# Hybrid layer kernel: reordered start of the timeline with its weight preparation, and a chunk-inverse recurrence that updates the transposed copy without retransposing each level

A Trainium2 kernel in raw Bass, reviewed for correctness before it was run.

## The reference

~~~python
import jax, jax.numpy as jnp
from jax import lax
import numpy as np
D_MODEL = 1024
BATCH = 1
SEQ = 512
DEPTH = 1
GDN_H = 4
GDN_DK = 128
GDN_DV = 128
GDN_W = GDN_H * GDN_DV
CONV_W = 4
CHUNK = 64
SB_H = 4
SB_D = 128
SB_W = SB_H * SB_D
Q_BLOCK = 128
MEM_H = 4
MEM_D = 128
MEM_W = MEM_H * MEM_D
N_MEM = 256
N_BRANCH = 3
D_FF = 4 * D_MODEL
EPS = 1e-6
IN_SIZES = (3 * GDN_W, GDN_W, GDN_H, GDN_H, 3 * SB_W, MEM_W, N_BRANCH * D_MODEL)
D_IN = sum(IN_SIZES)
kernel_name = "hybrid_gdn_stickbreak_memxattn_gated_merge"
def rms_norm(x, g):
    xf = x.astype(jnp.float32)
    y = xf * lax.rsqrt(jnp.mean(xf * xf, axis=-1, keepdims=True) + EPS)
    return (y * g.astype(jnp.float32)).astype(x.dtype)
def l2norm(x):
    return x * lax.rsqrt(jnp.sum(x * x, axis=-1, keepdims=True) + EPS)
def causal_dwconv(x, w):
    c = x.shape[-1]
    return lax.conv_general_dilated(
        x, w[:, None, :].astype(x.dtype), window_strides=(1,),
        padding=[(w.shape[0] - 1, 0)], dimension_numbers=("NWC", "WIO", "NWC"),
        feature_group_count=c)
def gated_delta_rule_chunked(q, k, v, g, beta):
    b, s, h, dk = q.shape
    dv = v.shape[-1]
    n = s // CHUNK
    def to_chunks(t):
        return jnp.moveaxis(t.reshape(b, n, CHUNK, h, *t.shape[3:]), 3, 1)
    qc, kc, vc, gc, bc = (to_chunks(t) for t in (q, k, v, g, beta))
    gc = jnp.cumsum(gc, axis=-1)
    idx = jnp.arange(CHUNK)
    causal = idx[:, None] >= idx[None, :]
    strict = idx[:, None] > idx[None, :]
    decay = jnp.exp(jnp.where(causal, gc[..., :, None] - gc[..., None, :], -jnp.inf))
    kb = kc * bc[..., None]
    vb = vc * bc[..., None]
    lower = jnp.where(strict, jnp.einsum("bhncd,bhnsd->bhncs", kb, kc) * decay, 0.0)
    eye = jnp.eye(CHUNK, dtype=jnp.float32)
    t_inv = lax.linalg.triangular_solve(eye + lower, jnp.broadcast_to(eye, lower.shape),
                                        left_side=True, lower=True, unit_diagonal=True)
    u = jnp.einsum("bhncs,bhnsv->bhncv", t_inv, vb)
    w = jnp.einsum("bhncs,bhnsk->bhnck", t_inv, kb * jnp.exp(gc)[..., None])
    a_qk = jnp.where(causal, jnp.einsum("bhncd,bhnsd->bhncs", qc, kc) * decay, 0.0)
    q_dec = qc * jnp.exp(gc)[..., None]
    k_dec = kc * jnp.exp(gc[..., -1:] - gc)[..., None]
    g_last = jnp.exp(gc[..., -1])
    xs = tuple(jnp.moveaxis(t, 2, 0) for t in (u, w, a_qk, q_dec, k_dec, g_last))
    def step(state, inp):
        u_i, w_i, a_i, qd_i, kd_i, gl_i = inp
        v_new = u_i - jnp.einsum("bhck,bhkv->bhcv", w_i, state)
        o_i = (jnp.einsum("bhck,bhkv->bhcv", qd_i, state)
               + jnp.einsum("bhcs,bhsv->bhcv", a_i, v_new))
        state = state * gl_i[..., None, None] + jnp.einsum("bhck,bhcv->bhkv", kd_i, v_new)
        return state, o_i
    s0 = jnp.zeros((b, h, dk, dv), jnp.float32)
    _, o = lax.scan(step, s0, xs)
    o = jnp.moveaxis(jnp.moveaxis(o, 0, 2), 1, 3)
    return o.reshape(b, s, h, dv)
def stick_breaking_attention(q, k, v):
    s = q.shape[2]
    scale = q.shape[-1] ** -0.5
    outs = []
    for blk in range(s // Q_BLOCK):
        q0 = blk * Q_BLOCK
        kl = q0 + Q_BLOCK
        z = jnp.einsum("bhqd,bhkd->bhqk", q[:, :, q0:kl], k[:, :, :kl]) * scale
        mask = jnp.arange(kl)[None, :] < (q0 + jnp.arange(Q_BLOCK))[:, None]
        log_1mb = jnp.where(mask, jax.nn.log_sigmoid(-z), 0.0)
        between = lax.cumsum(log_1mb, axis=3, reverse=True) - log_1mb
        att = jnp.where(mask, jnp.exp(jax.nn.log_sigmoid(z) + between), 0.0)
        outs.append(jnp.einsum("bhqk,bhkd->bhqd", att, v[:, :, :kl]))
    return jnp.concatenate(outs, axis=2)
def setup_inputs(seed: int = 0) -> dict:
    key = jax.random.key(seed)
    ks = jax.random.split(key, 24)
    f32 = jnp.float32
    nrm = lambda k, shape, scale: jax.random.normal(k, shape, f32) * scale
    gain = lambda k, n: 1.0 + 0.02 * jax.random.normal(k, (DEPTH, n), f32)
    dt = jnp.exp(jax.random.uniform(ks[5], (DEPTH, GDN_H), f32, np.log(1e-3), np.log(1e-1)))
    return {
        "x": nrm(ks[0], (BATCH, SEQ, D_MODEL), 1.0),
        "mem": nrm(ks[1], (BATCH, N_MEM, D_MODEL), 1.0),
        "norm1_g": gain(ks[2], D_MODEL),
        "w_in": nrm(ks[3], (DEPTH, D_MODEL, D_IN), D_MODEL ** -0.5),
        "conv_w": nrm(ks[4], (DEPTH, CONV_W, 3 * GDN_W), CONV_W ** -0.5),
        "a_log": jnp.log(jax.random.uniform(ks[6], (DEPTH, GDN_H), f32, 1.0, 16.0)),
        "dt_bias": jnp.log(jnp.expm1(dt)),
        "gdn_norm_g": gain(ks[7], GDN_DV),
        "sb_q_norm_g": gain(ks[8], SB_D),
        "sb_k_norm_g": gain(ks[9], SB_D),
        "mem_norm_g": gain(ks[10], D_MODEL),
        "w_mem_kv": nrm(ks[11], (DEPTH, D_MODEL, 2 * MEM_W), D_MODEL ** -0.5),
        "mem_q_norm_g": gain(ks[12], MEM_D),
        "mem_k_norm_g": gain(ks[13], MEM_D),
        "w_br_gdn": nrm(ks[14], (DEPTH, GDN_W, D_MODEL), GDN_W ** -0.5),
        "w_br_sb": nrm(ks[15], (DEPTH, SB_W, D_MODEL), SB_W ** -0.5),
        "w_br_mem": nrm(ks[16], (DEPTH, MEM_W, D_MODEL), MEM_W ** -0.5),
        "w_o": nrm(ks[17], (DEPTH, D_MODEL, D_MODEL), D_MODEL ** -0.5),
        "norm2_g": gain(ks[18], D_MODEL),
        "w_up": nrm(ks[19], (DEPTH, D_MODEL, D_FF), D_MODEL ** -0.5),
        "w_down": nrm(ks[20], (DEPTH, D_FF, D_MODEL), D_FF ** -0.5),
    }
def reference(x, mem, norm1_g, w_in, conv_w, a_log, dt_bias, gdn_norm_g, sb_q_norm_g, sb_k_norm_g,
              mem_norm_g, w_mem_kv, mem_q_norm_g, mem_k_norm_g, w_br_gdn, w_br_sb, w_br_mem, w_o,
              norm2_g, w_up, w_down):
    b, s, _ = x.shape
    f32 = jnp.float32
    splits = np.cumsum(IN_SIZES)[:-1].tolist()
    for l in range(DEPTH):
        h = rms_norm(x, norm1_g[l])
        proj = h @ w_in[l]
        gdn_qkv, gdn_z, gdn_a, gdn_b, sb_qkv, mem_q, gate_logits = jnp.split(proj, splits, axis=-1)
        gdn_qkv = jax.nn.silu(causal_dwconv(gdn_qkv, conv_w[l])).astype(f32)
        gq, gk, gv = jnp.split(gdn_qkv, 3, axis=-1)
        gq = l2norm(gq.reshape(b, s, GDN_H, GDN_DK)) * (GDN_DK ** -0.5)
        gk = l2norm(gk.reshape(b, s, GDN_H, GDN_DK))
        gv = gv.reshape(b, s, GDN_H, GDN_DV)
        beta = jax.nn.sigmoid(gdn_b.astype(f32))
        g = -jnp.exp(a_log[l].astype(f32)) * jax.nn.softplus(gdn_a.astype(f32) + dt_bias[l].astype(f32))
        o_gdn = gated_delta_rule_chunked(gq, gk, gv, g, beta)
        o_gdn = rms_norm(o_gdn, gdn_norm_g[l]) * jax.nn.silu(gdn_z.astype(f32).reshape(b, s, GDN_H, GDN_DV))
        y_gdn = o_gdn.reshape(b, s, GDN_W).astype(x.dtype) @ w_br_gdn[l]
        sq, sk, sv = jnp.split(sb_qkv, 3, axis=-1)
        sq = rms_norm(sq.reshape(b, s, SB_H, SB_D), sb_q_norm_g[l])
        sk = rms_norm(sk.reshape(b, s, SB_H, SB_D), sb_k_norm_g[l])
        sv = sv.reshape(b, s, SB_H, SB_D)
        to_bhsd = lambda t: jnp.transpose(t, (0, 2, 1, 3)).astype(f32)
        o_sb = stick_breaking_attention(to_bhsd(sq), to_bhsd(sk), to_bhsd(sv))
        y_sb = jnp.transpose(o_sb, (0, 2, 1, 3)).reshape(b, s, SB_W).astype(x.dtype) @ w_br_sb[l]
        kv = rms_norm(mem, mem_norm_g[l]) @ w_mem_kv[l]
        km, vm = jnp.split(kv, 2, axis=-1)
        km = rms_norm(km.reshape(b, N_MEM, MEM_H, MEM_D), mem_k_norm_g[l]).astype(f32)
        vm = vm.reshape(b, N_MEM, MEM_H, MEM_D).astype(f32)
        qm = rms_norm(mem_q.reshape(b, s, MEM_H, MEM_D), mem_q_norm_g[l]).astype(f32)
        p = jax.nn.softmax(jnp.einsum("bshd,bmhd->bhsm", qm, km) * (MEM_D ** -0.5), axis=-1)
        o_mem = jnp.einsum("bhsm,bmhd->bshd", p, vm).reshape(b, s, MEM_W).astype(x.dtype)
        y_mem = o_mem @ w_br_mem[l]
        g_gdn, g_sb, g_mem = jnp.split(jax.nn.sigmoid(gate_logits), N_BRANCH, axis=-1)
        mix = g_gdn * y_gdn + g_sb * y_sb + g_mem * y_mem
        x = x + mix @ w_o[l]
        h2 = rms_norm(x, norm2_g[l])
        x = x + jnp.square(jax.nn.relu(h2 @ w_up[l])) @ w_down[l]
    return x
_drawn_inputs = setup_inputs
def setup_inputs(seed=0):
    import zlib
    import numpy as np
    out = dict(_drawn_inputs(seed))
    spreads = {}
    factors = {'norm1_g': 4.036,
     'gdn_norm_g': 21.83,
     'sb_q_norm_g': 32.046,
     'sb_k_norm_g': 27.096,
     'mem_norm_g': 8.0,
     'mem_q_norm_g': 8.0,
     'mem_k_norm_g': 8.0,
     'norm2_g': 12.304}
    for name, (base, spread) in spreads.items():
        noise = np.random.default_rng([zlib.crc32(name.encode()), seed]).standard_normal(out[name].shape)
        drawn = base * np.exp(spread * noise) if base else spread * noise
        out[name] = __import__('jax').numpy.asarray(drawn.astype(out[name].dtype))
    for name, factor in factors.items():
        out[name] = (out[name] * factor).astype(out[name].dtype)
    return out
~~~

## The kernel before

This version passed the check below.

Parts that the change does not touch are left out, as marked.

~~~python
import numpy as np
import concourse.bass as bass
from concourse import mybir
from contextlib import ExitStack
def hybrid_layer_kernel(nc, x, mem, norm1_g, w_in, conv_w, a_log, dt_bias, gdn_norm_g, sb_q_norm_g,
                        sb_k_norm_g, mem_norm_g, w_mem_kv, mem_q_norm_g, mem_k_norm_g, w_br_gdn,
                        w_br_sb, w_br_mem, w_o, norm2_g, w_up, w_down, out):
    F32, F32R, I32 = mybir.dt.float32, mybir.dt.float32r, mybir.dt.int32
    ALU, ACT, AX = mybir.AluOpType, mybir.ActivationFunctionType, mybir.AxisListType
    P = 128
    SEQ, D = x.shape[1], x.shape[2]
    N_MEM = mem.shape[1]
    H, DH, CHUNK = 4, 128, 64
    HW = H * DH
    EPS = 1e-6
    TT, KT = SEQ // P, D // P
    MT = N_MEM // P
    FF = w_up.shape[2]
    KU = 2
    KH = 4
    SLOTS = 4
    UW = 512
    QUARTERS = FF // D
    SCALE = float(DH) ** -0.5
    MASKED = -1e30
    CONV = conv_w.shape[1]
    C_GDN, C_Z = 0, 3 * HW
    C_AB = C_Z + HW
    C_SB = C_AB + 2 * H
    C_MEMQ = C_SB + 3 * HW
    C_GATE = C_MEMQ + HW
# ... lines 32 to 37 left out
    UNITS = []
    def stage(name, i, w, col, act, kts, tiles, kind="tok", bank0=0, kt0=(0, 0), width=UW, ku=KU):
        for n, k in enumerate(range(0, kts, ku)):
            UNITS.append(dict(stage=name, i=i, src=w[:, k:k + ku, col:col + width], act=act[k // KH], kt0=kt0[k // KH] + k % KH,
                              first=n == 0, last=k + ku == kts, kind=kind,
                              outs=[(bank0 + j, j) for j in range(tiles)]))
# ... lines 44 to 53 left out
    GATE_OF = (1, 2, 0)
# ... lines 55 to 62 left out
    NU = len(UNITS)
    PIECES, BANK_USES = [], [0] * TT
    order = [(u, n) for n in range(TT) for u in range(2)]
    order += [(u, n) for u in range(2, NU) for n in range(len(UNITS[u]["outs"]))]
    for u, n in order:
        unit = UNITS[u]
        bank, j = unit["outs"][n]
        BANK_USES[bank] += unit["first"]
        ahead = {0: [-1, 0], 1: [], 2: [1, 2]}.get(u, [u]) if n == 0 else []
        PIECES.append(dict(unit=u, bank=bank, j=j, opens_unit=n == 0, use=BANK_USES[bank], done=len(PIECES) + 1,
                           ahead=ahead))
        unit["done"] = len(PIECES)
    EMPTIED = {(UNITS[p["unit"]]["stage"], UNITS[p["unit"]]["i"], p["j"]): (p["bank"], p["use"]) for p in PIECES}
    GU = KT // KU
    LOOP_GROUPS = 4
    LOOP_UNITS = LOOP_GROUPS * GU
    LOOP_PIECES = LOOP_UNITS * TT
    TIMELINE = []
    placed = [0]
    def pieces_of(stage_name, i):
        return [n for n, p in enumerate(PIECES)
                if (UNITS[p["unit"]]["stage"], UNITS[p["unit"]]["i"]) == (stage_name, i)]
    limit = [min(pieces_of("branch", 4))]
    def dense(n):
        n = max(0, min(n, limit[0] - placed[0]))
        placed[0] += n
        if n:
            TIMELINE.append(("dense", n))
    def dense_to(stage_name, i=0):
        dense(max(pieces_of(stage_name, i)) + 1 - placed[0])
    def step(name, *i):
        TIMELINE.append((name, *i))
    step("norm_squares", 0, 2)
    step("norm", 0, 1)
    step("norm", 1, 2)
    step("params", 0)
    step("norm_T", 0)
    step("norm_squares", 2, TT)
    step("norm", 2, TT)
    step("norm_T", 1)
    dense(2)
    step("norm_T", 2)
    dense(2)
    step("norm_T", 3)
    dense(2 * TT)
    step("params", 1)
    step("norm_squares", TT, TT + MT)
    step("norm", TT, TT + MT)
    dense(3)
    for i in range(TT, TT + MT):
        step("norm_T", i)
        dense(2)
    heads = 0
    dense_to("sbq")
    for name, tiles, then in (("sbq", TT, "sbk"), ("sbk", TT, "sbv"), ("memq", TT, "memk"), ("memk", MT, "memv")):
        dense_to(name)
        dense(4 if name == "memk" else 6)
        for _ in range(tiles):
            step("heads_T", heads)
            dense(1 if then.startswith("mem") else 2)
            heads += 1
        dense_to(then)
    dense_to("memv")
    for h in range(H):
        step("sb_scores", h)
        dense(5)
        if h == 2:
            step("silu", 0)
        elif h == 3:
            step("silu", 1)
        step("sb_suffix", h)
        dense(4)
        step("sb_out", h)
        dense(2)
    dense_to("conv", 2)
    dense_to("ab")
    step("qk_squares")
    dense(2)
    step("decay_logits")
    dense(3)
    step("decay_sums")
    step("silu", 2)
    dense(1)
    step("qk_sums")
    step("mem_scores", 0)
    dense(2)
    step("qk_norms")
    for h in range(H):
        if h + 1 < H:
            step("mem_scores", h + 1)
        dense(2)
        step("mem_T", h)
        dense(3)
        step("mem_out", h)
    LEVELS = [2, 4, 8, 16, 32]
    tile_steps = [(1, "gdn_gram"), (1, "gdn_out"), (5, "inv_T", 0), (1, "inv_X", 0), (1, "gdn_oT"), (1.5, "inv_P", 0)]
    for lv in range(1, len(LEVELS)):
        tile_steps += [(1, "inv_T", lv), (1, "inv_X", lv)]
        if lv == 1:
            tile_steps.append((0, "gdn_kT"))
        if lv == 2:
            tile_steps.append((0, "gdn_vT"))
        tile_steps.append((1, "inv_P", lv))
    tile_steps += [(1, "gdn_uw"), (1.25, "gdn_read", 0), (1, "gdn_update", 0), (1.25, "gdn_read", 1),
                   (1, "gdn_update", 1)]
    after = [(1, "gdn_out", TT - 1), (2, "gdn_oT", TT - 2), (5, "gdn_oT", TT - 1)]
    start, paced = placed[0], 0
    total = sum(TT * s[0] for s in tile_steps) + sum(s[0] for s in after) + 1
    def fill(weight):
        nonlocal paced
        paced += weight
        dense(start + int((limit[0] - start) * paced / total + 1e-6) - placed[0])
    for t in range(TT):
        for weight, name, *i in tile_steps:
            fill(weight)
            if name == "gdn_out":
                if t:
                    step("gdn_out", t - 1)
            elif name == "gdn_oT":
                if t == 2:
                    assert placed[0] > max(pieces_of("branch", 1))
                if t > 1:
                    step("gdn_oT", t - 2)
            else:
                step(name, t, *i)
    for weight, *last_steps in after:
        fill(weight)
        step(*last_steps)
    limit[0] = len(PIECES)
    dense_to("branch", 4)
    dense(2)
    step("mix_split", 0)
    dense_to("branch", 5)
    dense(2)
    step("mix_split", 1)
    dense_to("wo", 0)
    for t in range(TT):
        dense(3)
        step("x1_T", 0, t)
    dense_to("wo", 1)
    for t in range(TT):
        step("x1_T", 1, t)
        step("x1_norm", t)
    assert placed[0] == len(PIECES)
    ctx = ExitStack()
    with ctx:
        def sb(name, shape, dt=F32):
            return ctx.enter_context(nc.sbuf_tensor(name, shape, dt))
        w_raw = sb("w_raw", [P, SLOTS, KU * UW])
        w_hi = sb("w_hi", [P, SLOTS, KU * UW], F32R)
        w_lo = sb("w_lo", [P, SLOTS, KU * UW], F32R)
        act_A = sb("act_A", [P, 2, KT, SEQ], F32R)
        act_B = sb("act_B", [P, 2, KT, SEQ], F32R)
        ACTS = {"A": act_A, "B": act_B}
        MIX, MLP_IN, MIDDLE = ((act_B, KH), (act_A, 0)), ((act_A, KH), (act_B, 0)), ((act_A, 0), (act_B, KH))
# ... lines 218 to 239 left out
        NPAR = used[0]
# ... lines 241 to 257 left out
        banks = [ctx.enter_context(nc.psum_tensor(f"sum{i}", [P, UW], F32)) for i in range(TT)]
        pa = [ctx.enter_context(nc.psum_tensor(f"mixer{i}", [P, UW], F32)) for i in range(4)]
# ... lines 260 to 262 left out
            return c.unsqueeze(2).to_broadcast([P, H, DH])
        def all_heads(m):
            return m.unsqueeze(1).to_broadcast([P, H, P])
        names = """w_high w_ready piece_done
            par_g1 par_rows par_T_done par_decay params_ready masks_step ident_ready masks_ready x_landed0 x_landed1 x_landed2 x_landed3 m_landed0 m_landed1
            x_again stored
            norm_ss norm_factor norm_T_done norm_gained norm_hi act_ready
            gain_scaled head_scaled head_T_done head_ready
            conv_tap ab_T_done ab_tok ab_exp ab_ln glog_ready
            decay_sums decay_exps decay_tok
            sb_scored sb_abs sb_exp sb_ln sb_soft sb_summed sb_att sb_oT sb_hi sb_ready
            tanh_done silu_done qk_squared qk_summed qk_read factors_ready
            ms_scored ms_top ms_max ms_exp ms_prob ms_T ms_pT ms_oT ms_hi ms_ready
            mixed
            z_tanh g_bcast g_grams g_beta_row g_eg_row g_last g_decay_sub g_decay g_row_used g_masked g_q_dec
            g_kT_done g_vT_done g_k_scaled g_v_scaled i_T i_T_ready i_X i_X_copied i_P i_Tt i_C g_uw g_w g_read
            g_qs g_vnew g_upd g_o_sum g_state g_o_sq g_o_scaled g_oT g_o_hi g_ready state_zero
            mix_hi mix_ready x1T_done x1T_gained x1T_hi x1T_ready x1_ss mlp_scaled
            up_relu up_hi up_ready dve_order act_order""".split()
        S = {n: ctx.enter_context(nc.semaphore(n)) for n in names}
        raw_landed = [ctx.enter_context(nc.semaphore(f"raw_landed{i}")) for i in range(SLOTS)]
        bank_free = [ctx.enter_context(nc.semaphore(f"bank_free{i}")) for i in range(TT)]
        block = ctx.enter_context(nc.Block())
        def wait_emptied(eng, name, i, j):
            bank, use = EMPTIED[name, i, j]
            eng.wait_ge(bank_free[bank], use)
        def wait_mixed(eng, i, j):
            if i < 2:
                wait_emptied(eng, "branch", i, j)
            else:
                eng.wait_ge(S["mixed"], TT * (i - 2) + j + 1)
# ... lines 294 to 299 left out
        def norm_dest(i, half, part):
            buf, t = (act_A, i) if i < TT else (act_B, i - TT)
            return buf[:, part, KH * half:KH * half + KH, t * P:(t + 1) * P]
        def held(places, half, part, cols=slice(None)):
            buf, kt = places[half]
            return buf[:, part, kt:kt + KH, cols]
        HEADS = ([(sbq_T, t, g_sbq) for t in range(TT)] + [(sbk_T, t, g_sbk) for t in range(TT)] +
                 [(memq_T, t, g_mq) for t in range(TT)] + [(memk_T, t, g_mk) for t in range(MT)])
        HEAD_STAGE = {"sbq": 0, "sbk": TT, "memq": 2 * TT, "memk": 3 * TT}
        SBO = [0, SEQ, 2 * SEQ - P, 3 * SEQ - 3 * P, 4 * SEQ - 6 * P]
        SBW = SBO[TT]
# ... lines 311 to 313 left out
        ms_probs = [work[:, 4 * n:4 * n + 2, :] for n in range(2)]
        (g_kbg, g_decayed, g_lower, g_at, g_eg, g_state, g_Tt, g_T, g_X, g_C0, g_C1, g_wT, g_vnew, g_o,
         g_sq) = [heads_of(slab_M[:, i, :]) for i in range(8)] + [heads_of(work[:, i, :]) for i in range(7)]
        g_C = [g_C0, g_C1]
# ... lines 318 to 320 left out
        def o_bank(t):
            return pah[3]
        def load(sp, u, src, freed):
            kts, width = src.shape[1], src.shape[2]
            if freed is not None:
                sp.wait_ge(S["w_ready"], freed)
            sp.dma_start(w_raw[:, u % SLOTS, 0:kts * width].rearrange("p (t n) -> p t n", t=kts), src)\
              .then_inc(raw_landed[u % SLOTS], 16)
        @block.sync
        def _(sp):
            def load_x(i):
                sp.dma_start(norm_source(i), x[0, i * P:(i + 1) * P, :].rearrange("p (a n) -> p a n", a=2))\
                  .then_inc(S[f"x_landed{i}"], 16)
            row = 0
            def load_rows(src, rows, landed):
                nonlocal row
                sp.dma_start(rows[row:row + src.shape[0], :], src).then_inc(landed, 16)
                row += src.shape[0]
            load_x(0)
            load_rows(norm1_g[0].rearrange("(t p) -> t p", p=P), rows_g1, S["par_g1"])
            load_x(1)
            load(sp, 0, UNITS[0]["src"], None)
            load_x(2)
            load_x(3)
            for i in range(1, SLOTS):
                load(sp, i, UNITS[i]["src"], None)
            row = 0
            for src in (mem_norm_g, norm2_g, gdn_norm_g, sb_q_norm_g, sb_k_norm_g, mem_q_norm_g, mem_k_norm_g):
                load_rows(src[0].rearrange("(t p) -> t p", p=P), rows_more, S["par_rows"])
            load_rows(conv_w[0].rearrange("w (c p) -> (w c) p", p=P), rows_more, S["par_rows"])
            for i in range(MT):
                sp.dma_start(norm_source(TT + i), mem[0, i * P:(i + 1) * P, :].rearrange("p (a n) -> p a n", a=2))\
                  .then_inc(S[f"m_landed{i}"], 16)
            with nc.allow_non_contiguous_dma(reason="small parameters"):
                for dst, src in ((alog, a_log), (dtb, dt_bias)):
                    sp.dma_start(dst, src[0].partition_broadcast(P)).then_inc(S["par_decay"], 16)
            for u in range(SLOTS, NU):
                if UNITS[u]["stage"] == "branch" and UNITS[u]["first"] and UNITS[u]["i"] == 5:
                    sp.wait_ge(S["g_upd"], 2 * TT)
                    for t in range(TT):
                        sp.dma_start(norm_source(t), x[0, t * P:(t + 1) * P, :].rearrange("p (a n) -> p a n", a=2))\
                          .then_inc(S["x_again"], 16)
                load(sp, u, UNITS[u]["src"], u - SLOTS + 1)
            with sp.Fori(0, QUARTERS) as q:
                for n in range(LOOP_UNITS):
                    group, k = n // GU, KU * (n % GU)
                    if group < 2:
                        src = wup[:, k:k + KU, bass.ds(q * D + group * UW, UW)]
                    else:
                        src = wdown[:, bass.ds(q * KT + k, KU), (group - 2) * UW:(group - 1) * UW]
                    load(sp, NU + n, src, NU + n - SLOTS + 1 + q * LOOP_UNITS)
            for half in range(2):
                for t in range(TT):
                    sp.wait_ge(bank_free[t], BANK_USES[t] + (QUARTERS - 1) * LOOP_GROUPS + 3 + half)
                    sp.dma_start(out[0, t * P:(t + 1) * P, half * UW:(half + 1) * UW], slab_C[:, 2 * t + half, :])\
                      .then_inc(S["stored"], 16)
            sp.wait_ge(S["stored"], 16 * 2 * TT)
        @block.gpsimd
        def _(pool):
# ... lines 380 to 419 left out
            def low_part(u, n, count):
                slot = u % SLOTS
                pool.wait_ge(S["w_high"], count)
                pool.tensor_tensor(w_lo[:, slot, 0:n], w_raw[:, slot, 0:n], w_hi[:, slot, 0:n].bitcast(F32),
                                   ALU.subtract).then_inc(S["w_ready"], 1)
            for u, unit in enumerate(UNITS):
                low_part(u, unit["src"].shape[1] * unit["src"].shape[2], u + 1)
# ... lines 427 to 432 left out
        def _(pe):
# ... lines 434 to 441 left out
            def piece(p):
# ... lines 443 to 468 left out
                last.then_inc(S["piece_done"], 1)
            def four(dst, lhs, rhs, transpose=False):
                for h in range(H):
                    if transpose:
# ... lines 473 to 477 left out
            for what, *i in TIMELINE:
# ... lines 479 to 592 left out
                elif what == "mem_out":
# ... lines 594 to 599 left out
                    last.then_inc(S["ms_oT"], 1)
                elif what == "gdn_gram":
                    t = i[0]
                    pe.wait_ge(S["ms_ready"], H)
                    pe.wait_ge(S["factors_ready"], 1)
                    if t:
                        pe.wait_ge(S["g_state"], 2 * t)
                        pe.wait_ge(S["g_vnew"], 2 * t)
                    kT, qT = conv_tile(1, t), conv_tile(0, t)
                    for h in range(H):
                        last = pe.matmul(pah[3][:, h, :], glog[:, t, h:h + 1].to_broadcast([P, P]), tri_inc,
                                         start=True, stop=True)
                    last.then_inc(S["g_bcast"], 1)
                    four(pah[2], kT, qT)
                    four(pah[0], kT, kT).then_inc(S["g_grams"], 1)
                    pe.wait_ge(S["g_row_used"], t + 1)
                    for h in range(H):
                        last = pe.matmul(pah[3][:, h, :], bb[:, t, h:h + 1].to_broadcast([P, P]), ident,
                                         start=True, stop=True)
                    last.then_inc(S["g_beta_row"], 1)
                elif what == "inv_T":
                    t, n = i
                    pe.wait_ge(S["i_Tt"], 6 * t + n + 1)
                    four(pah[2], g_Tt, None, transpose=True).then_inc(S["i_T"], 1)
                elif what == "inv_X":
                    t, n = i
                    pe.wait_ge(S["i_T_ready"], 5 * t + n + 1)
                    pe.wait_ge(S["i_C"], 5 * t + n + 1)
                    four(pah[0], g_C[n % 2], g_T).then_inc(S["i_X"], 1)
                elif what == "inv_P":
                    t, n = i
                    pe.wait_ge(S["i_X_copied"], 5 * t + n + 1)
                    if t and n == 0:
                        pe.wait_ge(S["g_o_scaled"], t)
                    four(pah[1], g_X, g_Tt).then_inc(S["i_P"], 1)
                elif what == "gdn_kT":
                    t = i[0]
                    if t > 1:
                        pe.wait_ge(S["g_ready"], t - 1)
                    four(pah[3], conv_tile(1, t), None, transpose=True).then_inc(S["g_kT_done"], 1)
                elif what == "gdn_vT":
                    t = i[0]
                    pe.wait_ge(S["g_k_scaled"], t + 1)
                    four(pah[3], conv_tile(2, t), None, transpose=True).then_inc(S["g_vT_done"], 1)
                elif what == "gdn_uw":
                    t = i[0]
                    pe.wait_ge(S["i_Tt"], 6 * (t + 1))
                    pe.wait_ge(S["g_v_scaled"], t + 1)
                    four(pah[2], g_kbg, g_Tt).then_inc(S["g_uw"], 1)
                    for h in range(H):
                        pe.matmul(pah[0][:, h, :], g_Tt[:, h, :], conv_tile(2, t)[:, h, :], start=h == 0, stop=False,
                                  skip_group_check=True)
                elif what == "gdn_read":
                    t, c = i
                    r = slice(c * CHUNK, (c + 1) * CHUNK)
                    if c == 0:
                        pe.wait_ge(S["g_w"], t + 1)
                    if t == 0 and c == 0:
                        pe.wait_ge(S["state_zero"], 1)
                    else:
                        pe.wait_ge(S["g_state"], 2 * t + c)
                    for h in range(H):
                        last = pe.matmul(pah[0][r, h, :], g_wT[:, h, r], g_state[:, h, :], start=False, stop=True,
                                         skip_group_check=True)
                    last.then_inc(S["g_read"], 1)
                    if c == 0:
                        pe.wait_ge(S["g_q_dec"], t + 1)
# ... lines 667 to 669 left out
                    last.then_inc(S["g_qs"], 1)
                elif what == "gdn_update":
                    t, c = i
                    r = slice(c * CHUNK, (c + 1) * CHUNK)
# ... lines 674 to 681 left out
                    last.then_inc(S["g_o_sum"], 1)
                elif what == "gdn_oT":
                    t = i[0]
                    pe.wait_ge(S["g_o_scaled"], t + 1)
                    if t < TT - 2:
                        pe.wait_ge(S["i_Tt"], 6 * (t + 2) + 1)
                    elif t == TT - 1:
                        pe.wait_ge(S["g_ready"], TT - 1)
                    four(o_bank(t), heads_of(slab_Z[:, t, :]), None, transpose=True).then_inc(S["g_oT"], 1)
                elif what == "x1_T":
                    half, t = i
# ... lines 693 to 725 left out
        def _(act):
# ... lines 727 to 731 left out
            def evacuate(p):
                unit, j, bank = UNITS[p["unit"]], p["j"], p["bank"]
                name = unit["stage"]
                act.wait_ge(S["piece_done"], p["done"])
# ... lines 736 to 761 left out
            def high_part(u, n, landed, freed):
                slot = u % SLOTS
                act.wait_ge(raw_landed[slot], landed)
                if freed is not None:
                    act.wait_ge(S["piece_done"], freed)
                act.activation(w_hi[:, slot, 0:n], w_raw[:, slot, 0:n], ACT.Copy).then_inc(S["w_high"], 1)
            def high_part_ahead(u):
                u += SLOTS - 1
                n = UNITS[u]["src"].shape[1] * UNITS[u]["src"].shape[2] if u < NU else KU * UW
                high_part(u, n, 16 * (u // SLOTS + 1), UNITS[u - SLOTS]["done"] if u >= SLOTS else None)
            for what, *i in TIMELINE:
                if what == "dense":
                    for _ in range(i[0]):
                        p = PIECES[at[0]]
                        at[0] += 1
                        for u in p["ahead"]:
                            high_part_ahead(u)
                        if UNITS[p["unit"]]["last"]:
                            evacuate(p)
                elif what == "norm_squares":
                    for n in range(*i):
                        act.wait_ge(S[f"x_landed{n}" if n < TT else f"m_landed{n - TT}"], 16)
                        act.activation(slab_S[:, 2 * n:2 * n + 2, :], norm_source(n), ACT.Square,
                                       accum_out=ssx[:, n:n + 1]).then_inc(S["norm_ss"], 1)
                elif what == "norm_T":
                    n = i[0]
                    for half in range(2):
                        act.wait_ge(S["norm_gained"], 2 * n + half + 1)
                        act.activation(norm_dest(n, half, 0), norm_gained(n, half), ACT.Copy)\
                           .then_inc(S["norm_hi"], 1)
                    if n < 2:
                        high_part_ahead(n - SLOTS + 1)
                elif what == "heads_T":
                    m = i[0]
                    dst, t, gain = HEADS[m]
                    if m == 0:
                        act.wait_ge(S["gain_scaled"], 1)
                    act.wait_ge(S["head_T_done"], m + 1)
                    act.activation(dst[:, :, t * P:(t + 1) * P], pah[m % 4], ACT.Copy, scale=gain)\
                       .then_inc(S["head_ready"], 1)
                elif what == "sb_scores":
                    h = i[0]
                    for j, width in ((0, SEQ), (1, SEQ - P), (2, SEQ - P)):
                        act.wait_ge(S["sb_scored"], TT * h + (j + 1 if j < 2 else TT))
                        act.activation(sb_exps[:, SBO[j]:SBO[j] + width], pa[j][:, 0:width], ACT.Abs)\
                           .then_inc(S["sb_abs"], 1)
                    act.wait_ge(S["sb_abs"], 3 * (h + 1))
# ... lines 809 to 866 left out
                elif what == "mem_out":
                    h = i[0]
                    act.wait_ge(S["ms_oT"], h + 1)
                    act.activation(act_B[:, 0, H + h, :], pa[2][:, :], ACT.Copy).then_inc(S["ms_hi"], 1)
                elif what == "gdn_gram":
                    t = i[0]
                    act.wait_ge(S["ms_ready"], H)
                    act.wait_ge(S["g_decay_sub"], t + 1)
                    if t:
                        act.wait_ge(S["g_state"], 2 * t)
                    act.activation(gl, pah[3][:, :, CHUNK - 1::CHUNK], ACT.Exp).then_inc(S["g_last"], 1)
                    if t:
                        act.wait_ge(S["g_q_dec"], t)
                    act.activation(g_eg, pah[3], ACT.Exp).then_inc(S["g_row_used"], 1)
                    act.activation(g_decayed, g_decayed, ACT.Exp).then_inc(S["g_decay"], 1)
                elif what == "inv_T":
                    t, n = i
                    act.wait_ge(S["i_T"], 5 * t + n + 1)
                    act.activation(g_T, pah[2], ACT.Copy).then_inc(S["i_T_ready"], 1)
                elif what == "inv_X":
                    t, n = i
                    act.wait_ge(S["i_X"], 5 * t + n + 1)
                    if t + n:
                        act.wait_ge(S["i_P"], 5 * t + n)
                    act.activation(g_X, pah[0], ACT.Copy).then_inc(S["i_X_copied"], 1)
                elif what == "gdn_uw":
                    t = i[0]
                    act.wait_ge(S["g_uw"], t + 1)
                    act.activation(g_wT, pah[2], ACT.Copy, scale=-1.0).then_inc(S["g_w"], 1)
                elif what == "gdn_read":
                    t, c = i
                    r = slice(c * CHUNK, (c + 1) * CHUNK)
                    act.wait_ge(S["g_read"], 2 * t + c + 1)
                    act.activation(g_vnew[r], pah[0][r], ACT.Copy).then_inc(S["g_vnew"], 1)
                elif what == "gdn_out":
                    t = i[0]
                    act.wait_ge(S["g_o_sum"], 2 * (t + 1))
                    act.activation(g_sq, pah[1], ACT.Square).then_inc(S["g_o_sq"], 1)
                elif what == "gdn_oT":
                    t = i[0]
                    act.wait_ge(S["g_oT"], t + 1)
# ... lines 908 to 931 left out
            def relus(q, group):
                for j in range(TT):
                    n = TT * group + j
                    act.wait_ge(S["piece_done"], len(PIECES) + (GU * (group + 1) - 1) * TT + j + 1 + q * LOOP_PIECES)
                    b, uses = (n - 2) % TT, BANK_USES[(n - 2) % TT] + (n - 2) // TT + 1
                    act.wait_ge(bank_free[b], uses + q * LOOP_GROUPS)
# ... lines 938 to 941 left out
            def quarter(q, units):
                ahead = SLOTS - 1
                def high_parts(a, b):
                    for n in range(a, min(b, units)):
                        u = NU + ahead + n
                        freed = len(PIECES) + (ahead + n - SLOTS + 1) * TT
                        high_part(u, KU * UW, 16 * (u // SLOTS + 1) + q * (16 * LOOP_UNITS // SLOTS),
                                  freed + q * LOOP_PIECES)
# ... lines 950 to 958 left out
        def _(dve):
            at, order = [0], [0]
            def link(ins):
                order[0] += 1
                ins.then_inc(S["dve_order"], 1)
                dve.wait_ge(S["dve_order"], order[0])
            def rsqrt(dst, src, mult, add, v=None, a=None, src_read=None):
                n = src.shape[1]
                if v is None:
# ... lines 968 to 1025 left out
            for what, *i in TIMELINE:
# ... lines 1027 to 1038 left out
                elif what == "params":
# ... lines 1040 to 1042 left out
                    if n:
                        dve.wait_ge(S["params_ready"], 2)
                        dve.tensor_scalar(g_sbq, g_sbq, SCALE, None, ALU.mult)
                        dve.tensor_scalar(g_mq, g_mq, SCALE, None, ALU.mult).then_inc(S["gain_scaled"], 1)
                elif what == "norm_T":
                    n = i[0]
# ... lines 1049 to 1102 left out
                elif what == "qk_norms":
# ... lines 1104 to 1114 left out
                    dve.tensor_tensor(k_beta_decay, bb, eg, ALU.mult)
                    dve.tensor_scalar(v_beta, beta, 0.5, None, ALU.mult).then_inc(S["factors_ready"], 1)
                elif what == "mem_scores":
                    h = i[0]
# ... lines 1119 to 1125 left out
                    dve.wait_ge(S["ms_top"], 2 * (h + 1))
                    dve.tensor_scalar(top, total, -1.0, None, ALU.mult).then_inc(S["ms_max"], 1)
                    dve.wait_ge(S["ms_exp"], TT * (h + 1))
                    link(dve.reciprocal(top, total))
# ... lines 1130 to 1132 left out
                elif what == "mem_out":
                    h = i[0]
                    dve.wait_ge(S["ms_hi"], h + 1)
                    dve.tensor_tensor(act_B[:, 1, H + h, :], pa[2][:, :], act_B[:, 0, H + h, :].bitcast(F32),
                                      ALU.subtract).then_inc(S["ms_ready"], 1)
                elif what == "gdn_gram":
                    t = i[0]
                    if t == 0:
# ... lines 1141 to 1143 left out
                    for h in range(H):
                        ins = dve.tensor_scalar(g_decayed[:, h, :], pah[3][:, h, :], gcum[:, t, h:h + 1], 0.0,
                                                ALU.subtract, ALU.min)
                    ins.then_inc(S["g_decay_sub"], 1)
                    dve.wait_ge(S["g_decay"], t + 1)
# ... lines 1149 to 1156 left out
                    link(dve.tensor_tensor(g_lower, g_lower, pah[0], ALU.mult))
                    link(dve.tensor_tensor(g_Tt, g_lower, all_heads(lvl[0]), ALU.mult))
                    if t:
                        dve.wait_ge(S["g_o_sum"], 2 * t)
                    dve.tensor_tensor(g_at, g_decayed, pah[2], ALU.mult)
                    dve.scalar_tensor_tensor(out=g_Tt, in0=g_Tt, scalar=-1.0, in1=all_heads(ident), op0=ALU.mult,
                                             op1=ALU.add).then_inc(S["i_Tt"], 1)
                    dve.tensor_tensor(g_C[0], g_lower, all_heads(lvl[1]), ALU.mult).then_inc(S["i_C"], 1)
                    dve.wait_ge(S["g_row_used"], t + 1)
                    q = conv_tile(0, t)
                    dve.tensor_tensor(q, q, g_eg, ALU.mult).then_inc(S["g_q_dec"], 1)
                elif what == "gdn_kT":
                    t = i[0]
                    dve.wait_ge(S["g_kT_done"], t + 1)
                    dve.tensor_tensor(g_kbg, pah[3], per_head(k_beta_decay[:, t, :]), ALU.mult)
                    dve.tensor_tensor(conv_tile(1, t), pah[3], per_head(k_dec[:, t, :]), ALU.mult)\
                       .then_inc(S["g_k_scaled"], 1)
                elif what == "gdn_vT":
                    t = i[0]
                    dve.wait_ge(S["g_vT_done"], t + 1)
                    dve.tensor_tensor(conv_tile(2, t), pah[3], per_head(v_beta[:, t, :]), ALU.mult)\
                       .then_inc(S["g_v_scaled"], 1)
                elif what == "inv_P":
                    t, n = i
                    if n + 1 < len(LEVELS):
                        dve.tensor_tensor(g_C[(n + 1) % 2], g_lower, all_heads(lvl[n + 2]), ALU.mult)\
                           .then_inc(S["i_C"], 1)
                    dve.wait_ge(S["i_P"], 5 * t + n + 1)
                    dve.tensor_tensor(g_Tt, g_Tt, pah[1], ALU.subtract).then_inc(S["i_Tt"], 1)
                elif what == "gdn_read":
                    t, c = i
                    dve.wait_ge(S["g_qs"], 2 * t + c + 1)
                    link(dve.tensor_tensor(g_state, g_state, per_head(gl[:, :, c]), ALU.mult))
                elif what == "gdn_update":
                    t, c = i
                    dve.wait_ge(S["g_upd"], 2 * t + c + 1)
                    dve.tensor_tensor(g_state, g_state, pah[2], ALU.add).then_inc(S["g_state"], 1)
                elif what == "gdn_out":
                    t = i[0]
                    dve.wait_ge(S["g_o_sq"], t + 1)
                    link(dve.reduce_sum(sso, g_sq, axis=AX.X))
                    link(dve.tensor_tensor(sso, sso, rq2[:, t, :], ALU.mult))
                    rsqrt(rso, sso, 1.0 / DH, EPS)
# ... lines 1200 to 1202 left out
                    dve.tensor_tensor(z, g_o, z, ALU.mult).then_inc(S["g_o_scaled"], 1)
                elif what == "gdn_oT":
                    t = i[0]
                    hi, lo = (act_B[:, part, 0:H, t * P:(t + 1) * P] for part in range(2))
                    dve.wait_ge(S["g_o_hi"], t + 1)
                    dve.scalar_tensor_tensor(out=lo, in0=o_bank(t), scalar=g_gdn, in1=hi.bitcast(F32), op0=ALU.mult,
                                             op1=ALU.subtract).then_inc(S["g_ready"], 1)
                elif what == "mix_split":
                    half = i[0]
                    for k in range(KH):
                        dve.wait_ge(S["mix_hi"], KH * half + k + 1)
                        dve.tensor_tensor(held(MIX, half, 1)[:, k, :], slab_S[:, KH * half + k, :],
                                          held(MIX, half, 0)[:, k, :].bitcast(F32), ALU.subtract)\
                           .then_inc(S["mix_ready"], 1)
                elif what == "x1_T":
# ... lines 1218 to 1226 left out
                    dve.tensor_tensor(held(MLP_IN, half, 1, tokens), heads_of(work[:, n % 2, :]),
                                      held(MLP_IN, half, 0, tokens).bitcast(F32), ALU.subtract)\
                       .then_inc(S["x1T_ready"], 1)
                elif what == "x1_norm":
# ... lines 1231 to 1255 left out
_INS = ["x", "mem", "norm1_g", "w_in", "conv_w", "a_log", "dt_bias", "gdn_norm_g", "sb_q_norm_g", "sb_k_norm_g",
        "mem_norm_g", "w_mem_kv", "mem_q_norm_g", "mem_k_norm_g", "w_br_gdn", "w_br_sb", "w_br_mem", "w_o",
        "norm2_g", "w_up", "w_down"]
def kernel(**inputs):
# ... lines 1260 to 1263 left out
    for name in _INS:
        a = np.ascontiguousarray(inputs[name])
        arrays[f"in_{name}"] = a
        args.append(nc.dram_tensor(f"in_{name}", a.shape, mybir.dt.from_np(a.dtype), kind="ExternalInput").ap())
    shape = arrays["in_x"].shape
    args.append(nc.dram_tensor("layer_out", shape, mybir.dt.float32, kind="ExternalOutput").ap())
# ... lines 1270 to 1272 left out
~~~

## The change

The change shortens the start by grouping the norm transposes and the first dense pieces, loading the second weight unit earlier and taking weight preparation out of the norm steps. In the gated-delta inverse it transposes `g_Tt` only once per tile. For each later level it forms the transposed correction with a second matmul into `pah[2]` and lets VectorE subtract it from `g_T`, so a PE transpose and a ScalarE copy leave the serial chain of every later level. The pacing weights of the timeline are adjusted to match.

~~~diff
--- before.py
+++ after.py
@@ -97,15 +97,14 @@
     step("norm", 1, 2)
     step("params", 0)
     step("norm_T", 0)
     step("norm_squares", 2, TT)
+    step("norm_T", 1)
     step("norm", 2, TT)
-    step("norm_T", 1)
-    dense(2)
+    dense(4)
     step("norm_T", 2)
-    dense(2)
     step("norm_T", 3)
-    dense(2 * TT)
+    dense(4 + 2 * TT - 4)
     step("params", 1)
     step("norm_squares", TT, TT + MT)
     step("norm", TT, TT + MT)
     dense(3)
@@ -154,17 +153,17 @@
         step("mem_T", h)
         dense(3)
         step("mem_out", h)
     LEVELS = [2, 4, 8, 16, 32]
-    tile_steps = [(1, "gdn_gram"), (1, "gdn_out"), (5, "inv_T", 0), (1, "inv_X", 0), (1, "gdn_oT"), (1.5, "inv_P", 0)]
+    tile_steps = [(1, "gdn_gram"), (1, "gdn_out"), (5, "inv_T"), (1, "inv_X", 0), (1, "gdn_oT"), (2, "inv_P", 0)]
     for lv in range(1, len(LEVELS)):
-        tile_steps += [(1, "inv_T", lv), (1, "inv_X", lv)]
+        tile_steps.append((1, "inv_X", lv))
         if lv == 1:
             tile_steps.append((0, "gdn_kT"))
         if lv == 2:
             tile_steps.append((0, "gdn_vT"))
         tile_steps.append((1, "inv_P", lv))
-    tile_steps += [(1, "gdn_uw"), (1.25, "gdn_read", 0), (1, "gdn_update", 0), (1.25, "gdn_read", 1),
+    tile_steps += [(1, "gdn_uw"), (1.5, "gdn_read", 0), (1, "gdn_update", 0), (1.5, "gdn_read", 1),
                    (1, "gdn_update", 1)]
     after = [(1, "gdn_out", TT - 1), (2, "gdn_oT", TT - 2), (5, "gdn_oT", TT - 1)]
     start, paced = placed[0], 0
     total = sum(TT * s[0] for s in tile_steps) + sum(s[0] for s in after) + 1
@@ -274,9 +273,9 @@
             tanh_done silu_done qk_squared qk_summed qk_read factors_ready
             ms_scored ms_top ms_max ms_exp ms_prob ms_T ms_pT ms_oT ms_hi ms_ready
             mixed
             z_tanh g_bcast g_grams g_beta_row g_eg_row g_last g_decay_sub g_decay g_row_used g_masked g_q_dec
-            g_kT_done g_vT_done g_k_scaled g_v_scaled i_T i_T_ready i_X i_X_copied i_P i_Tt i_C g_uw g_w g_read
+            g_kT_done g_vT_done g_k_scaled g_v_scaled i_T i_T_ready i_X i_X_copied i_P i_Pt i_Tt i_C g_uw g_w g_read
             g_qs g_vnew g_upd g_o_sum g_state g_o_sq g_o_scaled g_oT g_o_hi g_ready state_zero
             mix_hi mix_ready x1T_done x1T_gained x1T_hi x1T_ready x1_ss mlp_scaled
             up_relu up_hi up_ready dve_order act_order""".split()
         S = {n: ctx.enter_context(nc.semaphore(n)) for n in names}
@@ -339,11 +338,12 @@
             load_x(0)
             load_rows(norm1_g[0].rearrange("(t p) -> t p", p=P), rows_g1, S["par_g1"])
             load_x(1)
             load(sp, 0, UNITS[0]["src"], None)
+            load(sp, 1, UNITS[1]["src"], None)
             load_x(2)
             load_x(3)
-            for i in range(1, SLOTS):
+            for i in range(2, SLOTS):
                 load(sp, i, UNITS[i]["src"], None)
             row = 0
             for src in (mem_norm_g, norm2_g, gdn_norm_g, sb_q_norm_g, sb_k_norm_g, mem_q_norm_g, mem_k_norm_g):
                 load_rows(src[0].rearrange("(t p) -> t p", p=P), rows_more, S["par_rows"])
@@ -617,10 +617,10 @@
                         last = pe.matmul(pah[3][:, h, :], bb[:, t, h:h + 1].to_broadcast([P, P]), ident,
                                          start=True, stop=True)
                     last.then_inc(S["g_beta_row"], 1)
                 elif what == "inv_T":
-                    t, n = i
-                    pe.wait_ge(S["i_Tt"], 6 * t + n + 1)
+                    t = i[0]
+                    pe.wait_ge(S["i_Tt"], 6 * t + 1)
                     four(pah[2], g_Tt, None, transpose=True).then_inc(S["i_T"], 1)
                 elif what == "inv_X":
                     t, n = i
                     pe.wait_ge(S["i_T_ready"], 5 * t + n + 1)
@@ -628,8 +628,11 @@
                     four(pah[0], g_C[n % 2], g_T).then_inc(S["i_X"], 1)
                 elif what == "inv_P":
                     t, n = i
                     pe.wait_ge(S["i_X_copied"], 5 * t + n + 1)
+                    pe.wait_ge(S["i_Tt"], 6 * t + n + 1)
+                    if n + 1 < len(LEVELS):
+                        four(pah[2], g_Tt, g_X).then_inc(S["i_Pt"], 1)
                     if t and n == 0:
                         pe.wait_ge(S["g_o_scaled"], t)
                     four(pah[1], g_X, g_Tt).then_inc(S["i_P"], 1)
                 elif what == "gdn_kT":
@@ -788,10 +791,8 @@
                     for half in range(2):
                         act.wait_ge(S["norm_gained"], 2 * n + half + 1)
                         act.activation(norm_dest(n, half, 0), norm_gained(n, half), ACT.Copy)\
                            .then_inc(S["norm_hi"], 1)
-                    if n < 2:
-                        high_part_ahead(n - SLOTS + 1)
                 elif what == "heads_T":
                     m = i[0]
                     dst, t, gain = HEADS[m]
                     if m == 0:
@@ -879,10 +880,10 @@
                         act.wait_ge(S["g_q_dec"], t)
                     act.activation(g_eg, pah[3], ACT.Exp).then_inc(S["g_row_used"], 1)
                     act.activation(g_decayed, g_decayed, ACT.Exp).then_inc(S["g_decay"], 1)
                 elif what == "inv_T":
-                    t, n = i
-                    act.wait_ge(S["i_T"], 5 * t + n + 1)
+                    t = i[0]
+                    act.wait_ge(S["i_T"], t + 1)
                     act.activation(g_T, pah[2], ACT.Copy).then_inc(S["i_T_ready"], 1)
                 elif what == "inv_X":
                     t, n = i
                     act.wait_ge(S["i_X"], 5 * t + n + 1)
@@ -1180,8 +1181,11 @@
                     t, n = i
                     if n + 1 < len(LEVELS):
                         dve.tensor_tensor(g_C[(n + 1) % 2], g_lower, all_heads(lvl[n + 2]), ALU.mult)\
                            .then_inc(S["i_C"], 1)
+                        dve.wait_ge(S["i_Pt"], 4 * t + n + 1)
+                        dve.wait_ge(S["i_T_ready"], 5 * t + n + 1)
+                        dve.tensor_tensor(g_T, g_T, pah[2], ALU.subtract).then_inc(S["i_T_ready"], 1)
                     dve.wait_ge(S["i_P"], 5 * t + n + 1)
                     dve.tensor_tensor(g_Tt, g_Tt, pah[1], ALU.subtract).then_inc(S["i_Tt"], 1)
                 elif what == "gdn_read":
                     t, c = i
~~~

## The check

The check is the build for the chip, then a run in the instruction-level simulator with its race detector on. The run must end, and the outputs must be finite and agree with the reference within bounds. The ways it can end:

A. it passes
B. a data race: two accesses to the same memory (SBUF, PSUM or DRAM) that nothing orders, a PSUM bank conflict among them
C. a semaphore race: a wait that different increments can meet, or an increment or clear that is not ordered with a wait and can change what the wait sees
D. deadlock or hang: instructions wait on each other for ever, whether the build finds the cycle, the simulator stops, or the run times out
E. NaN or inf turns up in an output or on the way
F. wrong values: finite, but they differ from the reference by more than the check allows
G. a read of memory that was never written or still holds another tile's data, or an access out of bounds
H. the build refuses the kernel: no space, an operand or instruction that the hardware rules do not allow, or a check of the builder such as low-precision accumulation
I. the chip stops the program with an error

## The review, before the run

**Weight pipeline at the start (least trusted).** Each unit needs three things: a load into `w_raw`, a ScalarE `high_part` into `w_hi`, and a GpSimd `low_part` gated only by `pool.wait_ge(S["w_high"], count)`.

Which `high_part` calls remain? The dense path uses `ahead = {0: [-1, 0], 1: [], 2: [1, 2]}.get(u, [u])`, and `high_part_ahead` adds `SLOTS - 1 = 3`. Piece 0 therefore prepares units 2 and 3, unit 2 prepares 4 and 5, and unit 3 prepares 6.

Units 0 and 1 came only from the deleted `if n < 2: high_part_ahead(n - SLOTS + 1)`, which resolves to u = 0 and u = 1. The change adds no replacement, and `ahead` is untouched.

Consequences, with numbers:
- The first increment of `w_high` is now unit 2's, after `raw_landed[2] >= 16`. It satisfies GpSimd's wait for count 1, so `low_part(0)` runs.
- `low_part(0)` reads `w_raw[:, 0]`. The only wait on that DMA was the removed `act.wait_ge(raw_landed[0], 16)`. Nothing else waits on `raw_landed[0]` until unit 4, which asks for 32. The chain DMA 2 → ScalarE → GpSimd does not contain a wait on `raw_landed[0]`, and completion is not FIFO per issuing engine (the Trainium skill, "DMA: Bandwidth & Descriptors"). The DMA write and the GpSimd read may therefore be unordered. The same goes for slot 1 through unit 3.
- The same instruction reads `w_hi[:, 0]`, which nothing has written, so it holds NaN. The matmuls of units 0 and 1 would consume that.
- `load(4)` waits only for `w_ready >= 1`, with no wait on `raw_landed[0]` behind it.
- `w_high` stays two short for the whole run. `low_part(v)` then follows `high_part(v+2)`, which still advances in the middle, but the last two low parts can never be released. A run that got that far would hang.

The possible race, uninitialised data and hang share one cause. The earliest event is `low_part(0)`, where the possible race and the NaN read meet in one instruction. A detector that checks accesses as they are issued reports the race.

**Start order otherwise.** `dense(4)` covers pieces (0,0), (1,0), (0,1), (1,1), which need only token tiles 0 and 1, and both `norm_T` steps precede it. `dense(4 + 2 * TT - 4)` is 8, so the total stays 12. Moving `load(sp, 1, ...)` keeps one load per slot.

**Inverse, counts.**
- `i_T` is one per tile and is waited at `t + 1`.
- `i_T_ready` gets one from ScalarE and four from VectorE, five per tile, matching `5 * t + n + 1`.
- `i_Pt` is four per tile, matching `4 * t + n + 1`.
- `i_Tt` stays at six per tile.
- The two writers of `i_T_ready` are ordered: the next tile's ScalarE copy follows PE's wait on `i_Tt >= 6 * t + 1`, which follows VectorE's earlier increments.

**Inverse, buffers.**
- `pah[2]`: PE overwrites it for level n only after `inv_X` has waited on `i_T_ready`, which follows the previous read. `gdn_uw` waits for `i_Tt >= 6 * (t + 1)`. Safe.
- `g_T`: VectorE overwrites it after `i_Pt`. That follows `inv_X` in PE order, so the read has finished. VectorE's own read after write has an explicit wait. Safe.
- `g_X`: ScalarE rewrites it after `i_P`, which is issued after the new matmul. Safe.
- `g_C` keeps its former ordering.

**Numerics.** X = CᵀT. The old product is XᵀTt = Tt·C·Tt, and the new one is Ttᵀ·X = T·Cᵀ·T, its transpose. The update is algebraically right, with fp32 tiles and one PSUM input per VectorE instruction.

**Timeline.** The weights sum to 25 per tile and 109 in all. At `gdn_oT` with t = 2 the fraction is 59/109, against 65/121 before, so dense progress there is slightly further along and the assertion should hold. `(5, "inv_T")` unpacks to `step("inv_T", t)`, which matches both handlers.

Chances: A 2%, B 52%, C 3%, D 13%, E 14%, F 1%, G 13%, H 1%, I 1%.

Forecast: B

## The result

The version read memory that it had not written, or went out of bounds.

~~~text
RuntimeError: Attempt to read data for sbuf tensor w_hi (id: 7) accessed memory that's uninitialized
~~~

## The repair

A later version passed the same check. Against the failing version:

~~~diff
--- before.py
+++ after.py
@@ -780,18 +780,20 @@
                         for u in p["ahead"]:
                             high_part_ahead(u)
                         if UNITS[p["unit"]]["last"]:
                             evacuate(p)
                 elif what == "norm_squares":
                     for n in range(*i):
                         act.wait_ge(S[f"x_landed{n}" if n < TT else f"m_landed{n - TT}"], 16)
                         act.activation(slab_S[:, 2 * n:2 * n + 2, :], norm_source(n), ACT.Square,
                                        accum_out=ssx[:, n:n + 1]).then_inc(S["norm_ss"], 1)
+                elif what == "norm" and i[0] < 2:
+                    high_part_ahead(i[0] - SLOTS + 1)
                 elif what == "norm_T":
                     n = i[0]
                     for half in range(2):
                         act.wait_ge(S["norm_gained"], 2 * n + half + 1)
                         act.activation(norm_dest(n, half, 0), norm_gained(n, half), ACT.Copy)\
                            .then_inc(S["norm_hi"], 1)
                 elif what == "heads_T":
                     m = i[0]
                     dst, t, gain = HEADS[m]
~~~

## Why

**The fault.** On ScalarE the change deletes two lines from the `norm_T` step:

`if n < 2:`
`high_part_ahead(n - SLOTS + 1)`

With `SLOTS = 4` and `u += SLOTS - 1` inside the helper, n = 0 gave unit 0 and n = 1 gave unit 1. These were the only printed calls that copied those two units from `w_raw` into `w_hi`.

The dense path does not cover them. `{0: [-1, 0], 1: [], 2: [1, 2]}.get(u, [u])` prepares units 2 and 3 at the first piece of unit 0, units 4 and 5 at unit 2, and unit 6 at unit 3.

**How the message comes about.**
1. The loads of units 0 to 3 go out without a wait.
2. At the first dense piece ScalarE runs `high_part` for unit 2. It waits for `raw_landed[2]`, writes `w_hi[:, 2]` and raises `w_high` to 1.
3. GpSimd's first low part, for unit 0, stands behind `pool.wait_ge(S["w_high"], count)` with count 1. The semaphore counts without naming a unit, so unit 2's increment releases it.
4. The low part reads `w_hi[:, slot, 0:n].bitcast(F32)` with slot 0. Nothing has written that slot. Its next writer would be unit 4, whose copy waits for unit 0's pieces to be done.

The tool names `w_hi` and uninitialised memory, which fits step 4. It names neither engine nor instruction. TensorE's reads of `w_hi` are in lines left out above, so the low part is the likely reader but is not proved to be.

**Other damage from the same cause.** The low part of unit 0 also reads `w_raw[:, 0]` with no visible wait on that load, because the wait on `raw_landed[0]` went with the deleted call. By the count, `w_high` ends two short, so the last two low parts would never be released. The run reported neither; it ended at the uninitialised read.

**The repair.** It adds one branch on ScalarE:

`elif what == "norm" and i[0] < 2:`
`high_part_ahead(i[0] - SLOTS + 1)`

The timeline has `("norm", 0, 1)` and `("norm", 1, 2)`, so the branch fires for units 0 and 1. The steps that begin at 2 and at `TT` are excluded. Both calls come before `dense(4)`, so ScalarE prepares units 0, 1, 2, 3 in that order and `w_high >= u + 1` again means that unit u is ready. The waits on `raw_landed[0]` and `raw_landed[1]` return with them.

This is a cure. It restores the missing writes, the missing DMA waits and the missing counts. It adds no deadlock, because those two loads depend on nothing from ScalarE. The copies now stand at the `norm` steps, ahead of the `norm_T` copies, and the early load of unit 1 suits that place.

**What is not involved.** The new inverse recurrence, `i_Pt`, the changed counts on `i_T`, the second writer of `i_T_ready`, the pacing weights, the `dense` counts and the moved load are all the same in the repaired version, which passes.

**Not settled.** The run itself does not show whether the detector would have reported `w_raw[:, 0]` had `w_hi` held data.

## On a chip

By the code it would do harm: the low parts of units 0 and 1 would be formed from whatever bytes `w_hi` held, and by the count `w_high` would end two short, so GpSimd would wait for ever near the end. This rests on the printed code, part of which is left out, and no chip run is shown.

## The review in hindsight

The review found the cause in full: the deleted call, the units it served, the released wait, and the instruction that reads `w_hi[:, 0]`, "which nothing has written". It chose another letter, B, and gave G 13%.

The step that went wrong is taking the DMA write and the GpSimd read as unordered, on which "A detector that checks accesses as they are issued reports the race." rests. That sentence also assumes that, of two faults in one instruction, the unordered access is reported first. Nothing in the code or the check's description says so.

The code did separate the two. The read of `w_hi[:, 0]` is bad in every schedule, since the next writer of that slot in the printed code is unit 4's copy, behind unit 0's own pieces. The race on `w_raw[:, 0]` depends on how the detector orders a load that was issued well before load 2, the one whose landing released `w_high`. The check names a read of never-written memory as an ending of its own, so the fault that holds in every order deserved the larger share.

The part on the inverse held up. The counts for the inverse, the buffer order of `pah[2]` and `g_T`, and the transposed update were called safe, and the repaired version passes with them unchanged.

## What to carry to other kernels

When a call is removed from a pipeline's start, list which iteration each remaining call serves and check that the first ones still have a producer. A counting semaphore does not say whose work was counted: here unit 2's increment met the wait meant for unit 0. When one instruction carries both a missing write and a missing wait, do not take it for granted that a race is reported; here the unwritten read was.
